# A change to a kernel

A Trainium2 kernel in raw Bass. Each change is traced through the code before it is run; then its result is given, and at the end why.

## The inputs

From the reference program:

~~~python
D_MODEL = 1024
BATCH = 1
SEQ = 512
DEPTH = 2
MEM_LEN = 256
EPS = 1e-6
N_EVEN = (DEPTH + 1) // 2
N_ODD = DEPTH // 2
HEAD_DIM = 64
SWA_Q_HEADS = (D_MODEL // 2) // HEAD_DIM
SWA_KV_HEADS = SWA_Q_HEADS // 4
WINDOW = 128
SWA_Q_COLS = SWA_Q_HEADS * HEAD_DIM
SWA_KV_COLS = SWA_KV_HEADS * HEAD_DIM
SWA_COLS = SWA_Q_COLS + 2 * SWA_KV_COLS
RWKV_HEADS = (D_MODEL // 2) // HEAD_DIM
RWKV_WIDTH = RWKV_HEADS * HEAD_DIM
RWKV_DECAY_RANK = 64
RWKV_A_RANK = 64
RWKV_GATE_RANK = 128
RWKV_COLS = 3 * RWKV_WIDTH + RWKV_DECAY_RANK + RWKV_A_RANK + RWKV_GATE_RANK
RWKV_LN_EPS = 64e-5
EVEN_IN_COLS = SWA_COLS + RWKV_COLS
EVEN_MIX_WIDTH = SWA_Q_COLS + RWKV_WIDTH
GLA_HEADS = 4
GLA_KEY_WIDTH = D_MODEL // 2
GLA_VAL_WIDTH = D_MODEL
GLA_DK = GLA_KEY_WIDTH // GLA_HEADS
GLA_DV = GLA_VAL_WIDTH // GLA_HEADS
GLA_GATE_RANK = 16
GLA_GATE_NORM = 16.0
GLA_CHUNK = 64
ODD_IN_COLS = 2 * GLA_KEY_WIDTH + 2 * GLA_VAL_WIDTH + GLA_GATE_RANK
XA_HEADS = 4
XA_HEAD_DIM = 128
~~~

The reference program's inputs, by name, type and shape:

~~~text
x: float32 [1, 512, 1024]
mem: float32 [1, 256, 1024]
norm_mix: float32 [2, 1024]
norm_xattn: float32 [2, 1024]
norm_moe: float32 [2, 1024]
norm_final: float32 [1024]
ev_w_in: float32 [1, 1024, 2560]
ev_sinks: float32 [1, 8]
ev_mu: float32 [1, 1792]
ev_w0: float32 [1, 512]
ev_w2: float32 [1, 64, 512]
ev_a0: float32 [1, 512]
ev_a2: float32 [1, 64, 512]
ev_g2: float32 [1, 128, 512]
ev_k_k: float32 [1, 512]
ev_k_a: float32 [1, 512]
ev_r_k: float32 [1, 8, 64]
ev_lnx_w: float32 [1, 512]
ev_lnx_b: float32 [1, 512]
ev_w_out: float32 [1, 1024, 1024]
od_w_in: float32 [1, 1024, 3088]
od_gate_up: float32 [1, 16, 512]
od_gate_b: float32 [1, 512]
od_onorm: float32 [1, 256]
od_w_out: float32 [1, 1024, 1024]
mem_norm: float32 [1024]
mem_wk: float32 [1024, 512]
mem_wv: float32 [1024, 512]
xa_wq: float32 [2, 1024, 512]
xa_wo: float32 [2, 512, 1024]
moe_w_group: float32 [2, 1024, 4]
moe_b_group: float32 [2, 4]
moe_w_expert: float32 [2, 1024, 32]
moe_b_expert: float32 [2, 32]
moe_w1: float32 [2, 32, 1024, 512]
moe_w3: float32 [2, 32, 1024, 512]
moe_w2: float32 [2, 32, 512, 1024]
~~~

## The kernel

This version passes the check below. Parts that the changes do not touch are left out, as marked.

~~~python
from contextlib import ExitStack
import concourse.bass as bass
from concourse import mybir
from concourse.alu_op_type import AluOpType as ALU
F32 = mybir.dt.float32
I32 = mybir.dt.int32
U32 = mybir.dt.uint32
ACT = mybir.ActivationFunctionType
AX = mybir.AxisListType
P = 128
SEQ, D, MEM = 512, 1024, 256
KD = D // P
TT = SEQ // P
MT = MEM // P
HD = 64
CH = 128
# ... lines 17 to 23 left out
NEG = -1e30
NG, NE, NX = 4, 8, 32
NR = NG + NX
# ... lines 27 to 33 stand in the diff
PARAMS = {}
NPAR = 0
for _name, _n in (("norm_mix", 16), ("norm_xattn", 16), ("norm_moe", 16), ("norm_final", 8), ("mem_norm", 8),
# ... lines 37 to 40 left out
LOADS = [("ev_kvx", 0), ("ev_q", 2), ("ev_k", 1), ("ev_r", 2), ("ev_v", 0), ("ev_o0", 1), ("ev_o1", 0),
# ... lines 42 to 46 left out
DONE = {"ev_kvx": ("proj_done", 8), "ev_q": ("proj_done", 6), "ev_k": ("proj_done", 12), "ev_r": ("post_v", 2),
        "ev_v": ("proj_done", 20), "ev_o0": ("res_done", 4), "ev_o1": ("res_done", 8),
        "xk": ("proj_done", 24), "xv": ("proj_done", 30), "xq0": ("proj_done", 28), "xo0": ("res_done", 16),
# ... lines 50 to 59 stand in the diff
SCORES = [(1, 0), (1, 1), (0, 0), (0, 1)]
TURN_BANK = (0, 2, 3, 0)
def use_of(name):
    slot, loaded, former = dict(LOADS)[name], 0, None
# ... lines 64 to 69 left out
class Steps:
    def __init__(self, eng, sem):
        self.eng, self.sem, self.n, self.base = eng, sem, 0, 0
    def did(self, ins):
        ins.then_inc(self.sem, 1)
        self.n += 1
    def settle(self):
        self.eng.wait_ge(self.sem, self.base + self.n)
    def then(self, ins):
        self.did(ins)
        self.settle()
    def enter(self, i, per):
        self.outer, self.per = self.base + self.n, per
        self.base, self.n = i * per + self.outer, 0
    def leave(self, trips):
        assert self.n == self.per, (self.n, self.per)
        self.base, self.n = 0, self.outer + trips * self.per
# ... lines 87 to 89 left out
def trunk(nc, a, hrows, out):
    with ExitStack() as ctx:
        KB = 1024
        cursor = [16512]
        def sb(name, shape, dt=F32, at=None):
            size = 4
            for n in shape[1:]:
                size *= n
            if at is None:
                at = cursor[0]
                cursor[0] += -(-size // 32) * 32
            return nc.alloc_sbuf_tensor_at(name, shape, dt, offset=at, align_bytes=4)
        XT = sb("XT", [P, KD, SEQ])
        HT_AT = cursor[0]
        HT = sb("HT", [P, KD, SEQ])
# ... lines 105 to 108 left out
        WORK = cursor[0]
        cursor[0] += 72 * KB
        ident = sb("ident", [P, P])
        ones = sb("ones", [P, P])
        pair = sb("pair", [P, P])
        tri = sb("tri", [P, 2, P])
# ... lines 115 to 118 left out
        bc = sb("bc", [P, 80])
        cst = sb("cst", [P, 2])
        small = sb("small", [P, 10, 8])
        assert cursor[0] <= nc.sbuf_usable_end, cursor[0]
        rs = sb("rs", [P, SEQ], at=WORK + 62 * KB)
        def col(name, k):
            c = PARAMS[name][0] + k
            return par[:, c:c + 1]
# ... lines 127 to 144 left out
        sp = sb("sp", [P, 8, 2 * P], at=S3 + 16 * KB)
# ... lines 146 to 208 left out
        xsq = sb("xsq", [P, KD, SEQ], at=WORK + 24 * KB)
# ... lines 210 to 212 left out
        xq = sb("xq", [P, 4, SEQ], at=WORK + 24 * KB)
# ... lines 214 to 268 stand in the diff
        hs = [sb(f"hs{b}", [P, FF], at=M3 + 12 * KB + 2 * KB * b) for b in range(2)]
        sl = [sb(f"sl{b}", [P, 4, BLK], at=M3 + 16 * KB + KB * b) for b in range(2)]
# ... lines 271 to 273 left out
        ps = ctx.enter_context(nc.psum_tensor("ps", [P, 8, 512], F32))
        s = {n: ctx.enter_context(nc.semaphore(n)) for n in (
# ... lines 276 to 281 left out
            "iv_tl", "iv_tr", "iv_u", "iv_ul", "iv_v", "iv_x", "akv_done", "akv_in", "wt_done", "wt_in", "u_done", "u_in",
# ... lines 283 to 289 stand in the diff
        w_loaded = [ctx.enter_context(nc.semaphore(f"w_loaded{i}")) for i in range(3)]
# ... lines 291 to 293 left out
        def _(sp):
# ... lines 295 to 330 left out
            def up_weights(L, b, e):
                up_half(L, b, e, 0)
                up_half(L, b, e, 1)
            def down_weights(L, b, e):
                sp.dma_start(W4[EXPERT[b] + 2], a["moe_w2"][L][e][0].rearrange("(p k) n -> p k n", p=P)).then_inc(w2_in[b], 16)
            def experts(L, pairs):
# ... lines 337 to 339 left out
                def up(b, i):
                    e = expert(b, i)
                    sp.wait_ge(s["hh_half"], i * 2 + (pairs * 2 + (b + L + 1)))
                    up_half(L, b, e, 0)
                    sp.wait_ge(s["hh_done"], i * 2 + (pairs * 2 + (b + L + 1)))
                    up_half(L, b, e, 1)
                def down(b, i):
# ... lines 347 to 358 stand in the diff
                up(1, 1)
# ... lines 360 to 388 left out
        def _(pool):
# ... lines 390 to 476 left out
            def add_squares(i, squares, width=SEQ):
                acc = squares[:, 0, :]
                for k in range(1, SQUARES_ADDED[i]):
                    pool.wait_ge(s["sq_ready"], KD * i + k + 1)
                    ins = g.tensor_tensor(acc, acc, squares[:, k, :], ALU.add)
                    if k + 1 < SQUARES_ADDED[i]:
                        st.then(ins)
                ins.then_inc(s["sq_added"], 1)
            def odd():
# ... lines 486 to 494 left out
                for c in range(NCH):
# ... lines 496 to 498 left out
                    g.tensor_tensor(yh, yh, grs[:, :, :].unsqueeze(2).broadcast_to([P, 4, 2, CH]), ALU.mult).then_inc(s["g_half"], 1)
                    pool.wait_ge(s["g_half"], c + 1)
# ... lines 501 to 545 stand in the diff
            sc = nc.scalar
            n = {"proj": 0, "norm": 0, "xt": 8}
            act.sem_inc(s["ck_y_in"], 1)
            act.sem_inc(s["y_in"], 1)
# ... lines 550 to 563 left out
            def norm(src, squares, width, early=False):
                for k in range(KD):
                    if early:
                        act.wait_ge(s["xt_ready"], n["xt"] - 7 + k)
                    sc.activation(squares[:, k, :], src[:, k, :], ACT.Square).then_inc(s["sq_ready"], 1)
                n["norm"] += 1
                act.wait_ge(s["sum_ready"], n["norm"])
                if n["norm"] > 1:
                    act.wait_ge(s["h_ready"], 8 * (n["norm"] - 1))
                inverse_root(rs[:, 0:width], ps[:, 7, 0:width], D, 0).then_inc(s["rstd_ready"], 1)
# ... lines 574 to 589 left out
            def even():
# ... lines 591 to 710 left out
                for q in range(4):
                    st.then(sc.activation(memT[:, 2 * q:2 * q + 2, :], ps[:, MEM_BANK[q], :].rearrange("p (k t) -> p k t", k=2), ACT.Copy))
                norm(memT, memN, MEM)
# ... lines 714 to 719 stand in the diff
                off = 4 * (L + 1)
                def exps(h):
                    act.wait_ge(s["sm_max"], off + h + 1)
                    for t in range(TT):
                        q = 4 * (h % 2) + t
                        ins = sc.activation(xp[:, h % 2, t, :], ps[:, 4 + 2 * (h % 2) + t // 2, MEM * (t % 2):MEM * (t % 2) + MEM], ACT.Exp,
                                            bias=snm[:, q:q + 1], scale=P ** -0.5, accum_out=sden[:, q:q + 1])
# ... lines 727 to 750 left out
            def odd():
# ... lines 752 to 773 left out
                with act.Fori(0, NCH) as c:
# ... lines 775 to 778 left out
                    sc.activation(gsq[:, :, :], y, ACT.Square).then_inc(s["g_sq"], 1)
                    sc.activation(HT[:, :, bass.ds(c * CH, CH)], y, ACT.Copy).then_inc(s["g_sq"], 1)
                    act.wait_ge(s["g_sum"], c + 1)
                    act.wait_ge(s["g_out"], c + 1)
# ... lines 783 to 801 stand in the diff
                    act.wait_ge(s["hh_done"], i * 2 + (pairs * 2 + (b + L + 3)))
                    sc.activation(hs[b][:, :].rearrange("p (k q) -> p k q", k=4), ps[:, 2 + b, :].rearrange("p (q k) -> p k q", k=4), ACT.Copy).then_inc(s["hs_in"], 1)
                def gate_hidden(b, i):
                    act.wait_ge(s["hs_turned"], i * 2 + (pairs * 2 + (b + 1)))
                    sc.activation(sl[b][:, :, :], ps[:, 4, :].rearrange("p (f c) -> p f c", f=4)[:, :, 0:BLK], ACT.Silu).then_inc(s["sl_in"], 1)
# ... lines 807 to 836 left out
        def _(pe):
            te = nc.tensor
            n = {"proj": 0, "norm": 0, "xt": 8, "added": 0}
            def mm(o, l, r, first=True, last=True):
                return te.matmul(o, l, r, start=first, stop=last)
# ... lines 842 to 849 left out
            def norm(dst, width):
                pe.wait_ge(s["xt_ready"], n["xt"])
                if n["norm"]:
                    pe.wait_ge(s["rstd_ready"], n["norm"])
                first = SQUARES_ADDED[n["norm"]]
                if first > 1:
                    n["added"] += 1
                    pe.wait_ge(s["sq_added"], n["added"])
                for k in [0] + list(range(first, KD)):
                    if k or first == 1:
                        pe.wait_ge(s["sq_ready"], KD * n["norm"] + k + 1)
                    ins = mm(ps[:, 7, 0:width], ones[:, :], dst[:, k, :], k == 0, k == KD - 1 or first == KD)
                ins.then_inc(s["sum_ready"], 1)
                n["norm"] += 1
            def normed(k):
                pe.wait_ge(s["h_ready"], 8 * (n["norm"] - 1) + k + 1)
# ... lines 866 to 893 left out
            def even():
# ... lines 895 to 1142 left out
                for mt in range(3, KD):
                    half_tile(mt)
                pe.wait_ge(s["post_v"], 2)
# ... lines 1146 to 1151 stand in the diff
                    pe.wait_ge(s["h_ready"], 16)
                    slot = weights("xk")
                    for j in range(4):
                        project(ps[:, n["proj"] % 2, 0:MEM], [(W8[slot][:, k, P * j:P * j + P], memN[:, k, :]) for k in range(KD)])
                slot = weights(f"xq{L}")
                off = 4 * (L + 1)
                base = n["proj"]
# ... lines 1159 to 1210 left out
                pv(2)
# ... lines 1212 to 1219 stand in the diff
                    slot = weights(name)
                    for j in range(4):
                        project(bank(), [(W8[slot][:, k, P * j:P * j + P], HT[:, k, :]) for k in range(KD)],
                                first=name == "od_q" and j == 0)
                for name in ("od_v0", "od_v1"):
                    slot = weights(name)
                    for t in range(TT):
                        project(bank(), [(HT[:, k, t * P:t * P + P], W8[slot][:, k, :]) for k in range(KD)])
                slot = weights("od_gd")
# ... lines 1229 to 1233 left out
                for name in ("od_og0", "od_og1"):
                    slot = weights(name)
# ... lines 1236 to 1266 left out
                pe.wait_ge(s["g_out"], NCH + 1)
# ... lines 1268 to 1280 stand in the diff
                        pe.wait_ge(s["h_taken"], TT * L + t - 1)
                    for k in range(KD):
# ... lines 1283 to 1307 stand in the diff
                        ins = te.transpose(ps[:, k // 4, P * (k % 4):P * (k % 4) + P], xg[:, k * P:k * P + P], ident[:, :])
                    ins.then_inc(s["xg_turned"], 1)
# ... lines 1310 to 1344 left out
                def pair_of_blocks(i, first=False):
# ... lines 1346 to 1350 left out
                    if not first:
                        pe.wait_ge(s["y_in"], i * 2 + (pairs * 2 + 1))
# ... lines 1353 to 1363 stand in the diff
                pe.wait_ge(s["y_in"], (trips + pairs) * 2 + 1)
                pe.wait_ge(s["spread_in"], trips + pairs)
                pe.wait_ge(s["add_in"], (trips + pairs) * 8 + 2)
                pe.sem_inc(s["go"], 1)
# ... lines 1368 to 1390 left out
        def _(dve):
            st = Steps(dve, s["v_step"])
            ve = nc.vector
            n = {"norm": 0, "xt": 8}
            def bcast(ap, shape):
                return ap.broadcast_to(shape)
# ... lines 1397 to 1399 left out
                ve.tensor_copy(XT[:, k, :], ps[:, k, :]).then_inc(s["xt_ready"], 1)
# ... lines 1401 to 1405 left out
            def norm(src, dst, width, gain, first):
                n["norm"] += 1
                dve.wait_ge(s["rstd_ready"], n["norm"])
                for k in range(KD):
                    ve.scalar_tensor_tensor(dst[:, k, :], src[:, k, :], col(gain, first + k), rs[:, 0:width], ALU.mult, ALU.mult).then_inc(s["h_ready"], 1)
# ... lines 1411 to 1415 left out
                    ve.tensor_tensor(XT[:, mt, :], ps[:, 2 + mt % 2, :], XT[:, mt, :], ALU.add).then_inc(s["xt_ready"], 1)
# ... lines 1417 to 1618 left out
            def odd():
# ... lines 1620 to 1643 left out
                with dve.Fori(0, NCH) as c:
                    st.enter(c, 1)
                    dve.wait_ge(s["g_mat"], c + 1)
                    ve.tensor_tensor(gat[:, :, :], ps[:, 1, :].rearrange("p (h t) -> p h t", h=4),
                                     bcast(tri[:, 1, :].unsqueeze(1), [P, 4, CH]), ALU.mult).then_inc(s["g_masked"], 1)
                    dve.wait_ge(s["g_added"], c + 3)
                    st.then(ve.tensor_tensor(gsn[:, :, :], ps[:, 4:6, :].rearrange("p b (h v) -> p (b h) v", h=2), gsn[:, :, :], ALU.add))
                    ve.tensor_tensor(gsn[:, :, :], gsn[:, :, :], bcast(gnext[:, :, bass.ds(c, 1)], [P, 4, 256]), ALU.mult).then_inc(s["g_state"], 1)
# ... lines 1652 to 1750 stand in the diff
                                     sl[b][:, :, :], ALU.mult).then_inc(s["act_in"], 1)
                def pair_of_blocks(i, first=False):
                    gated(0, i)
                    if not first:
                        for k in range(KD):
                            dve.wait_ge(s["added"], i * 8 + (pairs * 8 + (k + 1)))
                            ve.tensor_tensor(XT[:, k, :], ps[:, SUM_BANKS[k % 4], :], XT[:, k, :], ALU.add).then_inc(s["add_in"], 1)
# ... lines 1758 to 1764 stand in the diff
                    pair_of_blocks(i)
                dve.wait_ge(s["add_in"], (trips + pairs) * 8 + 2)
                for k in range(KD):
                    dve.wait_ge(s["added"], (trips + pairs) * 8 + (k + 1))
                    ve.tensor_tensor(XT[:, k, :], ps[:, SUM_BANKS[k % 4], :], XT[:, k, :], ALU.add).then_inc(s["xt_ready"], 1)
# ... lines 1770 to 1798 left out
~~~

## The check

Each version is built for the chip and then run in the instruction-level simulator with its race detector on. The run must end, and the outputs must be finite and agree with the reference within bounds. A version can fail by a data race, a semaphore race, a deadlock, NaN or inf, wrong values, a read of memory that it has not written, or a refusal by the build. The simulator fills memory that was never written with NaN and refuses most reads of bytes that still belong to an earlier tile. The race detector takes semaphore waits and drains, with what follows from them, as order. Queue order serves between TensorE's matmuls and transposes, except in the row-tile case below; on another engine it does not order a compute instruction's write after an earlier compute instruction's read, whatever the distance. It also counts as data races, when nothing orders them, two engines on one PSUM bank and 32-partition quadrant, reads included; two matmuls from different row tiles of one tiling mode into one bank and quadrant; and two Pool instructions in which different Q7 cores both read or both write the same 16 partitions, the cores being counted from each operand's start partition. A wait on an engine's compute instruction covers its earlier compute instructions. Most reads of SBUF or PSUM bytes last written under another tensor's name are refused, padding included.

## Change 1, to the kernel above

~~~diff
--- before.py
+++ after.py
@@ -27,7 +27,7 @@
 BLK = 64
 NBLK = 52
 NPAIR = NBLK // 2
-MIN_TRIPS, MAX_TRIPS = 2 * SEQ // BLK // 2, (2 * SEQ // BLK + NX) // 2
+MIN_TRIPS, MAX_TRIPS = NX // 2, (2 * SEQ // BLK + NX) // 2
 EXPERT = (3, 0)
 FF = 512
 SUM_BANKS = (0, 1, 5, 7)
@@ -50,10 +50,11 @@
         "od_q": ("proj_done", 34), "od_k": ("proj_done", 38), "od_v0": ("proj_done", 42), "od_v1": ("proj_done", 46),
         "od_gd": ("proj_done", 47), "od_og0": ("proj_done", 55), "od_og1": ("proj_done", 59),
         "od_o0": ("res_done", 24), "od_o1": ("res_done", 24), "xq1": ("proj_done", 63), "xo1": ("res_done", 32)}
-PLAN_V = 5
+PLAN_V, PLAN_P = 5, 4
 SCORES_AT, TURN_AT, PV_AT, SUM_AT = (1, 6, 12, 18), (5, 11, 17, 22), (6, 12, 18, 23), (8, 11)
 MEM_BANK = (0, 1, 4, 5)
-SQUARES_ADDED = (1, KD, KD - 1, KD - 1, 4, KD - 1, KD - 1, 4)
+SQUARES_ADDED = (1, KD, KD - 1, 4, KD - 1, 4)
+LOGITS_AT = (3, 5, 7)
 BONUS_BANK = (7, 6, 5, 7)
 GATE_AT = (16, 17, 19, 20)
 LORA_BANK = (2, 3, 4, 5, 6, 7, 2, 3)
@@ -214,55 +215,43 @@
         xo = sb("xo", [P, 4, SEQ], at=WORK + 32 * KB)
         xp = sb("xp", [P, 2, 4, MEM], at=WORK + 40 * KB)
         xpT = [sb(f"xpT{h}", [P, 2, SEQ], at=WORK + (48, 52, 56, 0)[h] * KB) for h in range(4)]
-        wr = sb("wr", [P, KD, NR], at=WORK)
-        hk = sb("hk", [P, TT, D], at=WORK + 4 * KB)
-        lg = sb("lg", [P, TT, NR], at=WORK + 20 * KB)
-        M0 = WORK + 20 * KB + 1024
-        glp = sb("glp", [P, TT, 8], at=M0)
-        g8 = sb("g8", [P, TT, 8], at=M0 + 128)
-        gi8 = sb("gi8", [P, TT, 8], U32, at=M0 + 256)
-        ein = sb("ein", [P, TT, 8], at=M0 + 384)
-        e8 = sb("e8", [P, TT, 8], at=M0 + 512)
-        ei8 = sb("ei8", [P, TT, 8], U32, at=M0 + 640)
-        gidx = sb("gidx", [P, TT], at=M0 + 768)
-        ogh = sb("ogh", [P, TT, 4], at=M0 + 784)
-        gex = sb("gex", [P, TT, 4], at=M0 + 848)
-        pg = sb("pg", [P, TT], at=M0 + 912)
-        dv = sb("dv", [P, TT], at=M0 + 928)
-        ee = sb("ee", [P, TT], at=M0 + 944)
-        gate = sb("gate", [P, TT, 2], at=M0 + 960)
-        eid = sb("eid", [P, TT, 2], at=M0 + 992)
-        M1 = M0 + 1024
-        oh = sb("oh", [P, TT, 2, NX], at=M1)
-        msk = sb("msk", [P, TT, NX], at=M1 + 1024)
-        rk = sb("rk", [P, TT, NX], at=M1 + 1536)
-        cn = sb("cn", [P, NX], at=M1 + 2048)
-        nb = sb("nb", [P, NX], at=M1 + 2176)
-        pend = sb("pend", [P, NX], at=M1 + 2304)
-        pst = sb("pst", [P, NX], at=M1 + 2432)
-        selr = sb("selr", [P, 8], at=M1 + 2560)
-        selp = sb("selp", [P, 8], at=M1 + 2592)
-        rq = sb("rq", [P, 8], at=M1 + 2624)
-        blk = sb("blk", [P, 8], at=M1 + 2656)
-        brk = sb("brk", [P, 8], at=M1 + 2688)
-        idc = sb("idc", [P, 1], I32, at=M1 + 2720)
-        nit = sb("nit", [P, 2], I32, at=M1 + 2752)
-        nitf = sb("nitf", [P, 2], at=M1 + 2760)
-        bei = sb("bei", [P, NBLK], I32, at=M1 + 2816)
-        bef = sb("bef", [P, NBLK], at=M1 + 3072)
-        idx = sb("idx", [P, NPAIR], I32, at=M1 + 3328)
-        slot_gate = sb("slot_gate", [P, NPAIR], at=M1 + 3328 + 256)
-        io = sb("io", [P, SEQ], at=M1 + 4096)
-        M2 = M1 + 4096 + 2048
-        io64 = sb("io64", [P, 8], at=M2)
-        tokid = sb("tokid", [P, TT], at=M2 + 32)
-        rhot = sb("rhot", [P, 8, BLK], at=M2 + 64)
-        bhot = sb("bhot", [P, 8, NBLK], at=M2 + 64 + 2048)
-        cmp = sb("cmp", [P, NBLK * NX], at=M2 + 64 + 4096)
-        bgate = sb("bgate", [P, 8, NBLK], at=M2 + 64 + 4096 + 4 * NBLK * NX)
-        slot_tok = sb("slot_tok", [P, NPAIR], at=M2 + 64 + 4096 + 4 * NBLK * (NX + 8))
+        io = sb("io", [P, SEQ], at=WORK)
+        io64 = sb("io64", [P, 8], at=WORK + 2 * KB)
+        tokid = sb("tokid", [P, TT], at=WORK + 2 * KB + 32)
+        desc = sb("desc", [P, NG], at=WORK + 2 * KB + 64)
+        idc = sb("idc", [P, 1], I32, at=WORK + 2 * KB + 96)
+        wr = sb("wr", [P, KD, NR], at=WORK + 4 * KB)
+        hk = sb("hk", [P, TT, D], at=WORK + 8 * KB)
+        sqm = sb("sqm", [P, 4, SEQ], at=WORK + 24 * KB)
+        LT = sb("LT", [P, SEQ], at=WORK + 62 * KB)
+        mroot = small[:, 9, 0:4]
+        mrs = small[:, 9, 4:8]
+        table = [WORK + 24 * KB]
+        def tab(name, shape, dt=F32):
+            size = 4
+            for n in shape[1:]:
+                size *= n
+            table[0] += -(-size // 32) * 32
+            return sb(name, shape, dt, at=table[0] - -(-size // 32) * 32)
+        lg, lx = tab("lg", [P, TT, NR]), tab("lx", [P, TT, NX])
+        gm, gd = tab("gm", [P, TT]), tab("gd", [P, TT])
+        ogh, gex = tab("ogh", [P, TT, NG]), tab("gex", [P, TT, NG])
+        e8, ei8 = tab("e8", [P, TT, 8]), tab("ei8", [P, TT, 8], U32)
+        pg, dv, ee = tab("pg", [P, TT]), tab("dv", [P, TT]), tab("ee", [P, TT])
+        gate, eid = tab("gate", [P, TT, 2]), tab("eid", [P, TT, 2])
+        oh, msk, nm = tab("oh", [P, TT, 2, NX]), tab("msk", [P, TT, NX]), tab("nm", [P, TT, 2])
+        hot = tab("hot", [P, TT, 2, BLK])
+        ov, ovend, ovst = tab("ov", [P, NX]), tab("ovend", [P, NX]), tab("ovst", [P, NX])
+        selr, selo, rq, rm = tab("selr", [P, 8]), tab("selo", [P, 8]), tab("rq", [P, 8]), tab("rm", [P, 8])
+        blk, brk = tab("blk", [P, 8]), tab("brk", [P, 8])
+        nit, nitf = tab("nit", [P, 2], I32), tab("nitf", [P, 2])
+        bei, bef = tab("bei", [P, NBLK], I32), tab("bef", [P, NBLK])
+        idx = tab("idx", [P, NPAIR], I32)
+        slot_gate, slot_tok = tab("slot_gate", [P, NPAIR]), tab("slot_tok", [P, NPAIR])
+        rhot, comb = tab("rhot", [P, 8, BLK]), tab("comb", [P, 8, 2, NBLK])
+        cmp = tab("cmp", [P, (NBLK - NX) * NX])
         M3 = WORK + 42 * KB
-        assert M2 + 64 + 4096 + 4 * NBLK * (NX + 9) <= M3
+        assert table[0] <= M3
         xg = sb("xg", [P, D], at=M3)
         xgT = sb("xgT", [P, KD, P], at=M3 + 4 * KB)
         ysb = sb("ysb", [P, D], at=M3 + 8 * KB)
@@ -283,7 +272,8 @@
             "g_cs", "g_exp", "g_scaled", "g_copied", "g_turned", "g_tok", "g_mat", "g_masked", "g_y", "g_sq", "g_sum", "g_ln", "g_rs",
             "g_added", "g_state", "g_half", "g_out",
             "mem_in", "mem_turned", "gup_in",
-            "hh_half", "wr_in", "plan_v", "plan_a", "plan_p", "plan_g", "first_in", "slots_in", "h_turned", "h_taken", "h_stored",
+            "hh_half", "wr_in", "mx_in", "mx_sq", "mx_added", "mx_sum", "mx_root", "mx_rs", "logit_done", "lt_in",
+            "plan_v", "plan_a", "plan_p", "plan_g", "slot_hot", "rows_made", "slots_in", "h_turned", "h_taken", "h_stored",
             "xg_turned", "xgT_in", "hh_done", "hs_in", "hs_turned", "sl_in", "act_in", "y_done", "y_in",
             "xg_in", "spread_in", "added", "add_in", "gb_step", "go",
             "f_turned", "f_taken", "out_stored")}
@@ -347,12 +337,9 @@
                     e = expert(b, i)
                     sp.wait_ge(s["y_done"], i * 2 + (pairs * 2 + (b + L + 1)))
                     down_weights(L, b, e)
-                sp.wait_ge(s["first_in"], L + 1)
-                sp.wait_ge(s["plan_p"], 3 * L + 1)
-                e = sp.value_load(bei[0:1, 1:2], min_val=0, max_val=NX - 1)
-                up_weights(L, 1, bass.ds(e, 1))
-                sp.wait_ge(s["xg_in"], pairs * 16 + 16 * (L + 1))
-                down_weights(L, 1, bass.ds(e, 1))
+                sp.wait_ge(s["res_done"], 16 * (L + 1))
+                up_weights(L, 1, slice(1, 2))
+                down_weights(L, 1, slice(1, 2))
                 sp.wait_ge(s["plan_v"], PLAN_V * (L + 1))
                 trips = sp.value_load(nit[0:1, 0:1], min_val=MIN_TRIPS, max_val=MAX_TRIPS)
                 up(0, 1)
@@ -501,45 +488,49 @@
                     g.tensor_tensor(y, y, og[:, :, c * CH:c * CH + CH], ALU.mult).then_inc(s["g_out"], 1)
                     if c + 2 < NCH:
                         copy(c + 2)
-            def moe(L, pairs):
-                pool.wait_ge(s["h_ready"], 8 * (4 + 3 * L))
+            def prepare(L):
+                pool.wait_ge(s["sm_pv"], 8 + 4 * L)
                 st.then(g.iota(io[:, :], pattern=[[1, SEQ]], base=0, channel_multiplier=0, allow_small_or_imprecise_dtypes=True))
                 st.then(g.iota(io64[:, :], pattern=[[64, 8]], base=0, channel_multiplier=0, allow_small_or_imprecise_dtypes=True))
+                st.then(g.iota(desc[:, :], pattern=[[-1, NG]], base=NG, channel_multiplier=0, allow_small_or_imprecise_dtypes=True))
                 g.iota(tokid[:, :], pattern=[[P, TT]], base=1, channel_multiplier=1,
                        allow_small_or_imprecise_dtypes=True).then_inc(s["plan_g"], 1)
-                def gather(column):
-                    st2.then(g.tensor_copy(idc[:, :], column))
+                st.then(g.memset(xg[:, :], 0.0))
+                for k in range(1, KD - 1):
+                    pool.wait_ge(s["mx_sq"], KD * L + k + 1)
+                    g.tensor_tensor(sqm[:, 0, :], sqm[:, 0, :], sqm[:, 1 + (k - 1) % 3, :], ALU.add).then_inc(s["mx_added"], 1)
+                    pool.wait_ge(s["mx_added"], (KD - 2) * L + k)
+            def moe(L, pairs):
+                def gather(column, count):
+                    g.tensor_copy(idc[:, :], column).then_inc(s["gb_step"], 1)
+                    pool.wait_ge(s["gb_step"], count)
                     pool.sem_inc(s["go"], 1)
                     g.indirect_dma_start(out=xg[:, :], out_offset=None, in_=hrows[:, :],
                                          in_offset=bass.IndirectOffsetOnAxis(ap=idc[:, :], axis=0),
                                          bounds_check=SEQ - 1, oob_is_err=False).then_inc(s["xg_in"], 16)
-                st.then(g.memset(xg[:, :], 0.0))
-                st2 = Steps(pool, s["gb_step"])
-                st2.base = pairs + L
                 pool.wait_ge(s["slots_in"], L + 1)
                 pool.wait_ge(s["h_stored"], 16 * TT * (L + 1))
-                gather(idx[:, 0:1])
+                gather(idx[:, 1:2], pairs + 1)
                 pool.wait_ge(s["plan_v"], PLAN_V * (L + 1))
                 trips = pool.value_load(nit[0:1, 0:1], min_val=MIN_TRIPS, max_val=MAX_TRIPS)
-                with pool.Fori(0, trips) as i:
-                    st2.enter(i, 1)
-                    pool.wait_ge(s["xg_in"], (i + (pairs + L + 1)) * 16)
-                    pool.wait_ge(s["xg_turned"], i + (pairs + L + 2))
-                    gather(idx[:, bass.ds(i + 1, 1)])
-                pool.wait_ge(s["xg_in"], (trips + 1 + pairs + L) * 16)
+                with pool.Fori(1, trips) as i:
+                    pool.wait_ge(s["xg_in"], i * 16 + pairs * 16)
+                    pool.wait_ge(s["xg_turned"], i + (pairs + 1))
+                    gather(idx[:, bass.ds(i + 1, 1)], i + (pairs + 1))
+                pool.wait_ge(s["xg_in"], trips * 16 + pairs * 16)
                 pool.sem_inc(s["go"], 1)
                 return trips
             even()
             add_squares(1, memN, MEM)
             add_squares(2, xsq)
+            prepare(0)
+            pairs = moe(0, 0)
             add_squares(3, HT)
-            pairs = moe(0, 0)
-            add_squares(4, HT)
             odd()
-            add_squares(5, xsq)
-            add_squares(6, HT)
+            add_squares(4, xsq)
+            prepare(1)
             moe(1, pairs)
-            add_squares(7, HT)
+            add_squares(5, HT)
         @block.scalar
         def _(act):
             st = Steps(act, s["a_step"])
@@ -714,6 +705,8 @@
                 n["xt"] += 8
             def cross(L):
                 norm(XT, xsq, SEQ, early=True)
+                for o, k, w in ((0, NG, a["moe_w_group"]), (NG, NX, a["moe_w_expert"])):
+                    act.dma_start(wr[:, :, o:o + k], w[L].rearrange("(k p) n -> p k n", p=P)).then_inc(s["wr_in"], 16)
                 if L == 0:
                     for j in range(4):
                         take(mkT[:, j, :], ps[:, n["proj"] % 2, 0:MEM])
@@ -783,19 +776,32 @@
                     inverse_root(grs[:, :, :].rearrange("p h t -> p (h t)"), ps[:, 6, :], 256, 0, s["g_ln"], c + 1).then_inc(s["g_rs"], 1)
                 n["xt"] += 8
             def moe(L, pairs):
-                for o, k, w in ((0, NG, a["moe_w_group"]), (NG, NX, a["moe_w_expert"])):
-                    act.dma_start(wr[:, :, o:o + k], w[L].rearrange("(k p) n -> p k n", p=P)).then_inc(s["wr_in"], 16)
-                norm(XT, HT, SEQ, early=True)
+                for k in range(KD):
+                    act.wait_ge(s["xt_ready"], n["xt"] - 7 + k)
+                    sc.activation(HT[:, k, :], XT[:, k, :], ACT.Copy, scale=col("norm_moe", 8 * L + k)).then_inc(s["mx_in"], 1)
+                    if k >= 4:
+                        act.wait_ge(s["mx_added"], (KD - 2) * L + k - 3)
+                    sc.activation(sqm[:, 0 if k == 0 else 1 + (k - 1) % 3, :], XT[:, k, :], ACT.Square).then_inc(s["mx_sq"], 1)
+                act.wait_ge(s["logit_done"], L + 1)
+                sc.activation(LT[0:NR, :], ps[0:NR, 4, :], ACT.Copy).then_inc(s["lt_in"], 1)
+                act.wait_ge(s["mx_sum"], L + 1)
+                sc.activation(mroot, ps[:, 7, 0:TT], ACT.Sqrt, bias=cst[:, 0:1], scale=1.0 / D).then_inc(s["mx_root"], 1)
+                act.wait_ge(s["mx_rs"], L + 1)
                 for t in range(TT):
                     act.wait_ge(s["h_turned"], TT * L + t + 1)
                     sc.activation(hk[:, t, :].rearrange("p (k q) -> p k q", k=KD),
-                                  ps[:, 2 * (t % 2):2 * (t % 2) + 2, :].rearrange("p b (q k) -> p k (b q)", k=KD), ACT.Copy).then_inc(s["h_taken"], 1)
+                                  ps[:, 2 * (t % 2):2 * (t % 2) + 2, :].rearrange("p b (q k) -> p k (b q)", k=KD), ACT.Copy,
+                                  scale=mrs[:, t:t + 1]).then_inc(s["h_taken"], 1)
                     act.wait_ge(s["h_taken"], TT * L + t + 1)
                     act.dma_start(hrows[t * P:t * P + P, :], hk[:, t, :]).then_inc(s["h_stored"], 16)
                 act.wait_ge(s["plan_v"], PLAN_V * L + 1)
                 sc.activation(gex[:, :, :], gex[:, :, :], ACT.Exp).then_inc(s["plan_a"], 1)
                 act.wait_ge(s["plan_v"], PLAN_V * L + 2)
                 sc.activation(ee[:, :], dv[:, :], ACT.Exp).then_inc(s["plan_a"], 1)
+                for h in range(2):
+                    act.wait_ge(s["rows_made"], 2 * L + h + 1)
+                    ins = sc.activation(xgT[:, 4 * h:4 * h + 4, :], ps[:, h, :].rearrange("p (k c) -> p k c", k=4), ACT.Copy)
+                ins.then_inc(s["xgT_in"], 1)
                 act.wait_ge(s["plan_v"], PLAN_V * (L + 1))
                 trips = act.value_load(nit[0:1, 0:1], min_val=MIN_TRIPS, max_val=MAX_TRIPS)
                 def take_hidden(b, i):
@@ -1146,6 +1152,15 @@
                 pe.wait_ge(s["half_in"], KD)
                 residual(lambda mt: [(W8[slots[mt // 4]][:, k, P * (mt % 4):P * (mt % 4) + P], HT[:, k, :]) for k in range(4, KD)], KD,
                          between=memory)
+            def logits(L, i):
+                if i == 0:
+                    pe.wait_ge(s["wr_in"], 32 * (L + 1))
+                for k in (2 * i, 2 * i + 1):
+                    pe.wait_ge(s["mx_in"], KD * L + k + 1)
+                    r = 64 * (k % 2)
+                    ins = mm(ps[r:r + NR, 4, :], wr[:, k, :], HT[:, k, :], k < 2, k >= KD - 2)
+                if i == 3:
+                    ins.then_inc(s["logit_done"], 1)
             def cross(L):
                 norm(xsq, SEQ)
                 if L == 0:
@@ -1212,8 +1227,11 @@
                 pv(3)
                 wo = weights(f"xo{L}")
                 pe.wait_ge(s["sm_pt"], off + TT)
+                def between(mt):
+                    if mt in LOGITS_AT:
+                        logits(L, LOGITS_AT.index(mt))
                 residual(lambda mt: [(W4[wo][:, k, P * mt:P * mt + P], xo[:, k, :]) for k in range(4)], 4,
-                         ready=lambda k: pe.wait_ge(s["sm_out"], off + k + 1))
+                         ready=lambda k: pe.wait_ge(s["sm_out"], off + k + 1), between=between)
             def odd():
                 norm(HT, SEQ)
                 for name in ("od_q", "od_k"):
@@ -1268,13 +1286,21 @@
                 slots = [weights("od_o0"), weights("od_o1")]
                 residual(lambda mt: [(W8[slots[mt // 4]][:, k, P * (mt % 4):P * (mt % 4) + P], HT[:, k, :]) for k in range(KD)], KD)
             def moe(L, pairs):
-                norm(HT, SEQ)
-                pe.wait_ge(s["wr_in"], 32 * (L + 1))
+                def token_sums(slot, first):
+                    for t in range(TT):
+                        ins = te.matmul(ps[:, 7, t:t + 1], sqm[:, slot, t * P:t * P + P], ones[:, 0:1], start=first and t == 0, stop=False,
+                                        skip_group_check=True)
+                    return ins
+                pe.wait_ge(s["mx_added"], (KD - 2) * (L + 1))
+                token_sums(0, True)
+                logits(L, 3)
+                pe.wait_ge(s["mx_sq"], KD * (L + 1))
+                token_sums(1, False).then_inc(s["mx_sum"], 1)
+                pe.wait_ge(s["lt_in"], 2 * (L + 1))
                 for t in range(TT):
-                    for k in range(KD):
-                        if t == 0:
-                            normed(k)
-                        ins = mm(ps[:, 4, 64 * t:64 * t + NR], HT[:, k, t * P:t * P + P], wr[:, k, :], k == 0, k == KD - 1)
+                    for r in range(2):
+                        h = slice(64 * r, 64 * r + NR)
+                        ins = mm(ps[:, 5 + r, 64 * t:64 * t + NR], LT[h, t * P:t * P + P], ident[h, h])
                 ins.then_inc(s["plan_p"], 1)
                 for t in range(TT):
                     if t >= 2:
@@ -1283,25 +1309,33 @@
                         ins = te.transpose(ps[:, 2 * (t % 2) + k // 4, P * (k % 4):P * (k % 4) + P], HT[:, k, t * P:t * P + P], ident[:, :])
                     ins.then_inc(s["h_turned"], 1)
                 pe.wait_ge(s["plan_v"], PLAN_V * L + 3)
-                for t in range(TT):
-                    for u in range(t + 1):
-                        mm(ps[:, 5, NX * t:NX * t + NX], (tri[:, 0, :] if u == t else ones[:, :]), msk[:, u, :], u == 0, u == t)
+                ins = te.matmul(ps[:, 4, 0:P], tri[:, 0, :], msk[:, :, :].rearrange("p t e -> p (t e)"), start=True, stop=False,
+                                skip_group_check=True)
+                for u in range(TT - 1):
+                    for t in range(u + 1, TT):
+                        ins = te.matmul(ps[:, 4, NX * t:NX * t + NX], ones[:, :], msk[:, u, :], start=False, stop=False, skip_group_check=True)
+                ins.then_inc(s["plan_p"], 1)
                 for u in range(TT):
-                    ins = mm(ps[:, 5, P:P + NX], ones[:, :], msk[:, u, :], u == 0, u == TT - 1)
+                    ins = mm(ps[:, 7, 0:NX], ones[:, :], msk[:, u, :], u == 0, u == TT - 1)
                 ins.then_inc(s["plan_p"], 1)
+                pe.wait_ge(s["h_taken"], TT * (L + 1))
+                pe.wait_ge(s["slot_hot"], L + 1)
+                for k in range(KD):
+                    for t in range(TT):
+                        ins = mm(ps[:, k // 4, P * (k % 4):P * (k % 4) + P], hk[:, t, k * P:k * P + P],
+                                 hot[:, t, :, :].rearrange("p j c -> p (j c)"), t == 0, t == TT - 1)
+                    if k % 4 == 3:
+                        ins.then_inc(s["rows_made"], 1)
                 pe.wait_ge(s["plan_v"], PLAN_V * L + 4)
-                for v, table in enumerate((bhot, bgate)):
-                    for b in range(2):
-                        for i in range(8):
-                            ins = mm(ps[64 * b:64 * b + 64, 6, 32 * v:32 * v + NPAIR], rhot[:, i, :],
-                                     table[:, i, :].rearrange("p (n b) -> p b n", b=2)[:, b, :], i == 0, i == 7)
+                for b in range(2):
+                    for i in range(8):
+                        ins = mm(ps[64 * b:64 * b + 64, 6, 0:2 * NPAIR], rhot[:, i, :],
+                                 comb[:, i, :, :].rearrange("p v (n b) -> p b v n", b=2)[:, b, :, :], i == 0, i == 7)
                 ins.then_inc(s["plan_p"], 1)
-                pe.wait_ge(s["plan_p"], 3 * (L + 1))
+                pe.wait_ge(s["plan_p"], PLAN_P * (L + 1))
                 pe.sem_inc(s["hh_done"], 1)
                 pe.sem_inc(s["hh_half"], 1)
                 pe.sem_inc(s["y_done"], 1)
-                pe.wait_ge(s["plan_v"], PLAN_V * (L + 1))
-                trips = pe.value_load(nit[0:1, 0:1], min_val=MIN_TRIPS, max_val=MAX_TRIPS)
                 def turn_rows(arrived):
                     pe.wait_ge(s["xg_in"], arrived)
                     for k in range(KD):
@@ -1353,11 +1387,12 @@
                         pe.wait_ge(s["spread_in"], i + pairs)
                         add_pair(lambda k: pe.wait_ge(s["add_in"], i * 8 + (pairs * 8 + (k - 1))))
                         pe.wait_ge(s["add_in"], i * 8 + (pairs * 8 + 8))
-                    turn_rows(i * 16 + (pairs * 16 + 16 * (L + 2)))
+                    turn_rows(i * 16 + (pairs * 16 + 16))
                     turn_hidden(1, i)
                     down(0, i)
-                turn_rows(pairs * 16 + 16 * (L + 1))
                 pair_of_blocks(0, first=True)
+                pe.wait_ge(s["plan_v"], PLAN_V * (L + 1))
+                trips = pe.value_load(nit[0:1, 0:1], min_val=MIN_TRIPS, max_val=MAX_TRIPS)
                 with pe.Fori(1, trips) as i:
                     pair_of_blocks(i)
                 down(1, trips - 1)
@@ -1652,99 +1687,105 @@
                     st.leave(NCH)
                 residual()
             def moe(L, pairs):
-                norm(XT, HT, SEQ, "norm_moe", 8 * L)
+                o = 8 + NR * L
+                dve.wait_ge(s["logit_done"], L + 1)
+                ve.tensor_copy(LT[64:64 + NR, :], ps[64:64 + NR, 4, :]).then_inc(s["lt_in"], 1)
+                dve.wait_ge(s["mx_root"], L + 1)
+                ve.reciprocal(mrs, mroot).then_inc(s["mx_rs"], 1)
                 dve.wait_ge(s["plan_g"], L + 1)
-                dve.wait_ge(s["plan_p"], 3 * L + 1)
-                o = 8 + NR * L
-                st.then(ve.memset(glp[:, :, :], NEG))
-                st.then(ve.tensor_tensor(lg[:, :, :], ps[:, 4, 0:256].rearrange("p (t n) -> p t n", t=TT)[:, :, 0:NR],
-                                         bcast(bc[:, o:o + NR].unsqueeze(1), [P, TT, NR]), ALU.add))
-                st.then(ve.tensor_copy(glp[:, :, 0:NG], lg[:, :, 0:NG]))
+                dve.wait_ge(s["mx_rs"], L + 1)
+                dve.wait_ge(s["plan_p"], PLAN_P * L + 1)
+                for r in range(2):
+                    for t in range(TT):
+                        ins = ve.scalar_tensor_tensor(lg[:, t, :], ps[:, 5 + r, 64 * t:64 * t + NR], mrs[:, t:t + 1],
+                                                      lg[:, t, :] if r else bc[:, o:o + NR], ALU.mult, ALU.add)
+                    st.then(ins)
+                groups = lg[:, :, 0:NG]
+                st.then(ve.tensor_reduce(gm[:, :], groups, AX.X, ALU.max))
+                ve.tensor_tensor(gex[:, :, :], groups, bcast(gm[:, :].unsqueeze(2), [P, TT, NG]), ALU.subtract).then_inc(s["plan_v"], 1)
+                st.then(ve.tensor_tensor(ogh[:, :, :], groups, bcast(gm[:, :].unsqueeze(2), [P, TT, NG]), ALU.is_equal))
+                st.then(ve.tensor_tensor(ogh[:, :, :], ogh[:, :, :], bcast(desc[:, :].unsqueeze(1), [P, TT, NG]), ALU.mult))
+                st.then(ve.tensor_reduce(gd[:, :], ogh[:, :, :], AX.X, ALU.max))
+                st.then(ve.tensor_tensor(ogh[:, :, :], ogh[:, :, :], bcast(gd[:, :].unsqueeze(2), [P, TT, NG]), ALU.is_equal))
+                st.then(ve.tensor_scalar(ogh[:, :, :], ogh[:, :, :], -NEG, NEG, ALU.mult, ALU.add))
+                st.then(ve.tensor_tensor(lx[:, :, :].rearrange("p t (g e) -> p t g e", g=NG),
+                                         lg[:, :, NG:NR].rearrange("p t (g e) -> p t g e", g=NG),
+                                         bcast(ogh[:, :, :].unsqueeze(3), [P, TT, NG, NE]), ALU.add))
                 for t in range(TT):
-                    ins = ve.max(g8[:, t, :], glp[:, t, :])
+                    ins = ve.max(e8[:, t, :], lx[:, t, :])
                 st.then(ins)
                 for t in range(TT):
-                    ins = ve.max_index(gi8[:, t, :], g8[:, t, :], glp[:, t, :])
+                    ins = ve.max_index(ei8[:, t, :], e8[:, t, :], lx[:, t, :])
                 st.then(ins)
-                ve.tensor_tensor(gex[:, :, :], lg[:, :, 0:NG], bcast(g8[:, :, 0:1], [P, TT, NG]), ALU.subtract).then_inc(s["plan_v"], 1)
-                st.then(ve.tensor_copy(gidx[:, :].unsqueeze(2), gi8[:, :, 0:1]))
-                st.then(ve.tensor_tensor(ogh[:, :, :], bcast(io[:, 0:NG].unsqueeze(1), [P, TT, NG]),
-                                         bcast(gidx[:, :].unsqueeze(2), [P, TT, NG]), ALU.is_equal))
-                prod = cmp[:, 0:TT * NX].rearrange("p (t e g) -> p t e g", t=TT, e=NE)
-                for g in range(NG):
-                    ins = ve.tensor_tensor(prod[:, :, :, g], lg[:, :, NG + NE * g:NG + NE * g + NE], bcast(ogh[:, :, g:g + 1], [P, TT, NE]), ALU.mult)
-                st.then(ins)
-                st.then(ve.tensor_reduce(ein[:, :, :], prod, AX.X, ALU.add))
-                for t in range(TT):
-                    ins = ve.max(e8[:, t, :], ein[:, t, :])
-                st.then(ins)
-                for t in range(TT):
-                    ins = ve.max_index(ei8[:, t, :], e8[:, t, :], ein[:, t, :])
-                st.then(ins)
-                ve.tensor_tensor(dv[:, :].unsqueeze(2), e8[:, :, 1:2], e8[:, :, 0:1], ALU.subtract).then_inc(s["plan_v"], 1)
                 st.then(ve.tensor_copy(eid[:, :, :], ei8[:, :, 0:2]))
-                st.then(ve.scalar_tensor_tensor(eid[:, :, :], bcast(gidx[:, :].unsqueeze(2), [P, TT, 2]), float(NE), eid[:, :, :], ALU.mult, ALU.add))
                 st.then(ve.tensor_tensor(oh[:, :, :, :].rearrange("p t c e -> p (t c) e"), bcast(io[:, 0:NX].unsqueeze(1), [P, 8, NX]),
                                          bcast(eid[:, :, :].rearrange("p t c -> p (t c)").unsqueeze(2), [P, 8, NX]), ALU.is_equal))
+                ve.tensor_tensor(dv[:, :].unsqueeze(2), e8[:, :, 1:2], e8[:, :, 0:1], ALU.subtract).then_inc(s["plan_v"], 1)
                 ve.tensor_tensor(msk[:, :, :], oh[:, :, 0, :], oh[:, :, 1, :], ALU.add).then_inc(s["plan_v"], 1)
-                dve.wait_ge(s["plan_p"], 3 * L + 2)
-                ve.tensor_copy(rk[:, :, :], ps[:, 5, 0:P].rearrange("p (t e) -> p t e", t=TT))
-                st.then(ve.tensor_copy(cn[:, :], ps[:, 5, P:P + NX]))
-                c8 = cmp[:, 0:NX * 8].rearrange("p (e k) -> p e k", k=8)
-                st.then(ve.tensor_tensor(c8, bcast(cn[:, :].unsqueeze(2), [P, NX, 8]), bcast(io64[:, :].unsqueeze(1), [P, NX, 8]), ALU.is_gt))
-                st.then(ve.tensor_reduce(nb[:, :], c8, AX.X, ALU.add))
-                st.then(ve.tensor_scalar(nb[:, 0:1], nb[:, 0:1], 1.0, None, ALU.max))
-                st.then(ve.tensor_tensor_scan(pend[:, :], ones[:, 0:NX], nb[:, :], 0.0, ALU.mult, ALU.add))
-                st.then(ve.tensor_tensor(pst[:, :], pend[:, :], nb[:, :], ALU.subtract))
-                def experts_of(lo, hi):
-                    ce = cmp[:, 0:(hi - lo) * NX].rearrange("p (b e) -> p b e", e=NX)
-                    st.then(ve.tensor_tensor(ce, bcast(pend[:, :].unsqueeze(1), [P, hi - lo, NX]),
-                                             bcast(io[:, lo:hi].unsqueeze(2), [P, hi - lo, NX]), ALU.is_le))
-                    st.then(ve.tensor_reduce(bef[:, lo:hi], ce, AX.X, ALU.add))
-                    st.then(ve.tensor_scalar(bef[:, lo:hi], bef[:, lo:hi], float(NX - 1), None, ALU.min))
-                    st.then(ve.tensor_copy(bei[:, lo:hi], bef[:, lo:hi]))
-                experts_of(0, 2)
-                dve.sem_inc(s["first_in"], 1)
+                dve.wait_ge(s["plan_v"], PLAN_V * L + 3)
+                st.then(ve.tensor_scalar(nm[:, :, :], msk[:, :, 0:2], -1000.0, 1000.0, ALU.mult, ALU.add))
+                rank = ps[:, 4, 0:P].rearrange("p (t e) -> p t e", t=TT)
+                dve.wait_ge(s["plan_p"], PLAN_P * L + 2)
+                st.then(ve.tensor_tensor(nm[:, :, :], rank[:, :, 0:2], nm[:, :, :], ALU.add))
+                ve.tensor_tensor(hot[:, :, :, :].rearrange("p t j c -> p (t j) c"), bcast(io[:, 0:BLK].unsqueeze(1), [P, 8, BLK]),
+                                 bcast(nm[:, :, :].rearrange("p t j -> p (t j)").unsqueeze(2), [P, 8, BLK]), ALU.is_equal).then_inc(s["slot_hot"], 1)
                 oh8 = oh[:, :, :, :].rearrange("p t c e -> p (t c) e")
                 pe8 = cmp[:, 0:8 * NX].rearrange("p (i e) -> p i e", i=8)
                 for ci in range(2):
-                    ins = ve.tensor_tensor(cmp[:, 0:8 * NX].rearrange("p (t c e) -> p t c e", t=TT, c=2)[:, :, ci, :], oh[:, :, ci, :], rk[:, :, :], ALU.mult)
+                    ins = ve.tensor_tensor(cmp[:, 0:8 * NX].rearrange("p (t c e) -> p t c e", t=TT, c=2)[:, :, ci, :], oh[:, :, ci, :], rank, ALU.mult)
                 st.then(ins)
                 st.then(ve.tensor_reduce(selr[:, :], pe8, AX.X, ALU.add))
-                st.then(ve.tensor_tensor(pe8, oh8, bcast(pst[:, :].unsqueeze(1), [P, 8, NX]), ALU.mult))
-                st.then(ve.tensor_reduce(selp[:, :], pe8, AX.X, ALU.add))
-                r8 = cmp[:, 0:64].rearrange("p (i k) -> p i k", k=8)
-                st.then(ve.tensor_tensor(r8, bcast(selr[:, :].unsqueeze(2), [P, 8, 8]), bcast(io64[:, :].unsqueeze(1), [P, 8, 8]), ALU.is_ge))
-                st.then(ve.tensor_reduce(rq[:, :], r8, AX.X, ALU.add))
-                st.then(ve.tensor_scalar(rq[:, :], rq[:, :], -1.0, None, ALU.add))
-                st.then(ve.tensor_tensor(blk[:, :], selp[:, :], rq[:, :], ALU.add))
-                st.then(ve.scalar_tensor_tensor(brk[:, :], rq[:, :], -float(BLK), selr[:, :], ALU.mult, ALU.add))
-                st.then(ve.tensor_tensor(rhot[:, :, :], bcast(io[:, 0:BLK].unsqueeze(1), [P, 8, BLK]), bcast(brk[:, :].unsqueeze(2), [P, 8, BLK]), ALU.is_equal))
-                st.then(ve.tensor_tensor(bhot[:, :, :], bcast(io[:, 0:NBLK].unsqueeze(1), [P, 8, NBLK]), bcast(blk[:, :].unsqueeze(2), [P, 8, NBLK]), ALU.is_equal))
+                dve.wait_ge(s["plan_p"], PLAN_P * L + 3)
+                c7 = cmp[:, 0:NX * 7].rearrange("p (e k) -> p e k", k=7)
+                st.then(ve.tensor_tensor(c7, bcast(ps[:, 7, 0:NX].unsqueeze(2), [P, NX, 7]), bcast(io64[:, 1:8].unsqueeze(1), [P, NX, 7]), ALU.is_gt))
+                st.then(ve.tensor_reduce(ov[:, :], c7, AX.X, ALU.add))
+                r7 = cmp[:, 0:56].rearrange("p (i k) -> p i k", k=7)
+                st.then(ve.tensor_tensor(r7, bcast(selr[:, :].unsqueeze(2), [P, 8, 7]), bcast(io64[:, 1:8].unsqueeze(1), [P, 8, 7]), ALU.is_ge))
+                ve.tensor_tensor_scan(ovend[:, :], ones[:, 0:NX], ov[:, :], 0.0, ALU.mult, ALU.add)
+                st.then(ve.tensor_reduce(rq[:, :], r7, AX.X, ALU.add))
+                st.then(ve.tensor_tensor(ovst[:, :], ovend[:, :], ov[:, :], ALU.subtract))
+                st.then(ve.tensor_tensor(pe8, oh8, bcast(ovst[:, :].unsqueeze(1), [P, 8, NX]), ALU.mult))
+                st.then(ve.tensor_reduce(selo[:, :], pe8, AX.X, ALU.add))
+                eid8 = eid[:, :, :].rearrange("p t c -> p (t c)")
+                ve.scalar_tensor_tensor(brk[:, :], rq[:, :], -float(BLK), selr[:, :], ALU.mult, ALU.add)
+                ve.tensor_scalar(rm[:, :], rq[:, :], 1.0, None, ALU.min)
+                st.then(ve.scalar_tensor_tensor(selo[:, :], selo[:, :], float(NX - 1), rq[:, :], ALU.add, ALU.add))
+                st.then(ve.tensor_tensor(selo[:, :], selo[:, :], eid8, ALU.subtract))
+                st.then(ve.tensor_tensor(selo[:, :], selo[:, :], rm[:, :], ALU.mult))
+                st.then(ve.tensor_tensor(blk[:, :], selo[:, :], eid8, ALU.add))
+                bhot, bgate = comb[:, :, 0, :], comb[:, :, 1, :]
+                ve.tensor_tensor(rhot[:, :, :], bcast(io[:, 0:BLK].unsqueeze(1), [P, 8, BLK]), bcast(brk[:, :].unsqueeze(2), [P, 8, BLK]), ALU.is_equal)
+                st.then(ve.tensor_tensor(bhot, bcast(io[:, 0:NBLK].unsqueeze(1), [P, 8, NBLK]), bcast(blk[:, :].unsqueeze(2), [P, 8, NBLK]), ALU.is_equal))
                 dve.wait_ge(s["plan_a"], 2 * L + 2)
                 st.then(ve.tensor_reduce(pg[:, :], gex[:, :, :], AX.X, ALU.add))
                 st.then(ve.tensor_scalar(dv[:, :], ee[:, :], 1.0, None, ALU.add))
                 st.then(ve.tensor_tensor(pg[:, :], pg[:, :], dv[:, :], ALU.mult))
                 st.then(ve.reciprocal(gate[:, :, 0:1], pg[:, :].unsqueeze(2)))
                 st.then(ve.tensor_tensor(gate[:, :, 1:2], gate[:, :, 0:1], ee[:, :].unsqueeze(2), ALU.mult))
-                st.then(ve.tensor_tensor(bgate[:, :, :], bhot[:, :, :], bcast(gate[:, :, :].rearrange("p t c -> p (t c)").unsqueeze(2), [P, 8, NBLK]), ALU.mult))
+                st.then(ve.tensor_tensor(bgate, bhot, bcast(gate[:, :, :].rearrange("p t c -> p (t c)").unsqueeze(2), [P, 8, NBLK]), ALU.mult))
                 for t in range(TT):
                     ins = ve.tensor_scalar(bhot[:, 2 * t:2 * t + 2, :], bhot[:, 2 * t:2 * t + 2, :], tokid[:, t:t + 1], None, ALU.mult)
                 ins.then_inc(s["plan_v"], 1)
-                dve.wait_ge(s["plan_p"], 3 * L + 3)
-                st.then(ve.tensor_copy(slot_gate[:, :], ps[:, 6, 32:32 + NPAIR]))
+                more = NBLK - NX
+                ce = cmp[:, 0:more * NX].rearrange("p (b e) -> p b e", e=NX)
+                st.then(ve.tensor_tensor(ce, bcast(ovend[:, :].unsqueeze(1), [P, more, NX]), bcast(io[:, 0:more].unsqueeze(2), [P, more, NX]), ALU.is_le))
+                st.then(ve.tensor_reduce(bef[:, NX:NBLK], ce, AX.X, ALU.add))
+                ve.tensor_copy(bei[:, 0:NX], io[:, 0:NX])
+                st.then(ve.tensor_scalar(bef[:, NX:NBLK], bef[:, NX:NBLK], float(NX - 1), None, ALU.min))
+                ve.tensor_copy(bei[:, NX:NBLK], bef[:, NX:NBLK])
+                st.then(ve.tensor_scalar(cmp[:, 0:8], io[:, 0:8], 2.0, ovend[:, NX - 1:NX], ALU.mult, ALU.is_lt))
+                st.then(ve.tensor_reduce(nitf[:, 0:1], cmp[:, 0:8], AX.X, ALU.add))
+                st.then(ve.tensor_scalar(nitf[:, 0:1], nitf[:, 0:1], float(NX // 2), None, ALU.add))
+                ve.tensor_copy(nit[:, 0:1], nitf[:, 0:1]).then_inc(s["plan_v"], 1)
+                dve.wait_ge(s["plan_p"], PLAN_P * (L + 1))
+                st.then(ve.tensor_copy(slot_gate[:, :], ps[:, 6, NPAIR:2 * NPAIR]))
                 st.then(ve.tensor_scalar(idx[:, :], ps[:, 6, 0:NPAIR], -1.0, None, ALU.add))
                 ve.tensor_copy(slot_tok[:, :], idx[:, :]).then_inc(s["slots_in"], 1)
-                experts_of(2, NBLK)
-                st.then(ve.tensor_scalar(cmp[:, 0:NBLK // 2], io[:, 0:NBLK // 2], 2.0, pend[:, NX - 1:NX], ALU.mult, ALU.is_lt))
-                st.then(ve.tensor_reduce(nitf[:, 0:1], cmp[:, 0:NBLK // 2], AX.X, ALU.add))
-                ve.tensor_copy(nit[:, 0:1], nitf[:, 0:1]).then_inc(s["plan_v"], 1)
                 dve.wait_ge(s["plan_v"], PLAN_V * (L + 1))
                 trips = dve.value_load(nit[0:1, 0:1], min_val=MIN_TRIPS, max_val=MAX_TRIPS)
                 def take_rows(turned):
                     dve.wait_ge(s["xg_turned"], turned)
                     ve.tensor_copy(xgT[:, :, :], ps[:, 0:2, :].rearrange("p b (k c) -> p (b k) c", k=4)).then_inc(s["xgT_in"], 1)
-                take_rows(pairs + (L + 2))
                 def gated(b, i):
                     dve.wait_ge(s["sl_in"], i * 2 + (pairs * 2 + (b + 1)))
                     ve.tensor_tensor(act_[b][:, :, :], ps[:, 4, :].rearrange("p (f c) -> p f c", f=4)[:, :, BLK:2 * BLK],
@@ -1758,7 +1799,7 @@
                     at = slice(0, 1) if first else bass.ds(i, 1)
                     ve.tensor_scalar(spread[:, :], io[:, :], slot_tok[:, at], slot_gate[:, at],
                                      ALU.is_equal, ALU.mult).then_inc(s["spread_in"], 1)
-                    take_rows(i + (pairs + (L + 3)))
+                    take_rows(i + (pairs + 2))
                     gated(1, i)
                 pair_of_blocks(0, first=True)
                 with dve.Fori(1, trips) as i:
~~~

### Trace

1. The diff, in order.
- Constants: MIN_TRIPS 16, PLAN_P=4, six SQUARES_ADDED entries, LOGITS_AT.
- SBUF: io, tokid, desc, idc at WORK; wr at +4 KB, hk at +8 KB, sqm at +24 KB, LT at +62 KB (over rs); mroot/mrs in `small`; a table from +24 KB.
- Semaphores: mx_*, lt_in, slot_hot, rows_made are new.
- SP: expert 1's weights are loaded statically after res_done.
- Pool: prepare() with iotas and square sums; gathers start at idx column 1.
- ScalarE: wr DMAs move to cross; HT, sqm, LT, mroot, pair 0's xgT.
- TensorE: logits inside the residual (bank 4), token sums (7), turned logits (5, 6), ranks (4), counts (7), rows (0, 1), slots (6).
- VectorE: new routing with 32 home blocks plus overflow.

2. Table space. lg 576, lx 512, gm+gd 64, ogh+gex 128, e8+ei8 256, pg/dv/ee 96, gate+eid 64, oh 1024, msk 512, nm 32, hot 2048, ov group 384, sel group 128, blk/brk 64, nit/nitf 64, bei+bef 448, idx 128, slot pair 256, rhot 2048, comb 3328, cmp 2560: 14720 B against 18432. It fits. The largest cmp view is 20*32=640 floats, exactly its size.

3. Norm numbering. Two norms vanish, leaving even, mem, cross 0, odd, cross 1, final. Pool's add_squares indices 1, 2, 3, 4, 5 match entries 8, 7, 4, 7, 4. TensorE, ScalarE and VectorE each drop the MoE norm, so h_ready and sq_ready stay consistent in printed lines.

4. sqm ring. k=1..7 use slots 1,2,3,1,2,3,1. ScalarE at k=4 waits `mx_added` 6L+1 (slot 1 consumed), at k=7 6L+4 (k=4's add, slot 1 again). Pool adds k=1..6, each add waited. TensorE takes slot 0 after 6(L+1) and slot 1 (k=7) after mx_sq 8(L+1). Token sums: t=0 starts and clears bank 7's bits, columns 1..3 overwrite, the second pass accumulates, as the Trainium skill's PSUM page describes.

5. Can logits inside the residual deadlock? mt=3 needs mx_in 0 and 1, hence xt_ready of tiles 0 and 1; mt=5 needs 2, 3; mt=7 needs 4, 5. ScalarE's extra waits reach only Pool, whose prepare needs sm_pv, already passed. No cycle. Outputs start at partitions 0 and 64 with 36 rows: separate quadrants, each group having its own start. The xo readiness waits precede mt=3, so bank 4's score readers are finished.

6. Bank 4 is then read by ScalarE (0:36) and VectorE (64:100): quadrants 0-1 against 2-3, no collision by that PSUM page. TensorE waits lt_in 2(L+1), needing both increments. LT overwrites rs; rs's readers incremented h_ready, which TensorE consumed before logit_done. Rows read from LT are exactly those written.

7. Do the two row tiles share a bank? `ps[:, 5 + r, ...]` puts row 0's in bank 5 and row 64's in bank 6. Later bank 6 writes follow plan_v 4, after VectorE waited on plan_p. Closed.

8. Removed `xt_ready` wait before the transposes into banks 2, 3: mx_sq 8(L+1) comes after ScalarE read XT tile 7 behind xt_ready, so VectorE has read bank 3. HT is complete for the same reason.

9. VectorE writes lg over sqm: it waits plan_p 4L+1, after both token sums and Pool's adds. Its arithmetic: the two halves times mrs plus bias; desc breaks ties to the first group; ogh becomes 0 or -1e30, so max over 32 gives global ids. Masked values are finite.

10. Layout arithmetic. ov counts thresholds 64..448 below cnt, ceil(cnt/64)-1 for a nonempty expert. rq=floor(rank/64). rq=0 gives blk=eid; rq=1 gives ovst+31+1=32+ovst. Overflow is at most 15 blocks, trips=16+ceil(ov/2)≤24, gather column up to 24 of 26, bei up to 47 of 52. Columns of comb: 0:26 token, 26:52 gate, read as such. The moving operand is [2, 26] against a flat 52 output; counts agree, though the builder's view of the ranks is not printed.

11. plan_v: gex, dv, msk, bhot, nit = 5. plan_p: turned logits, ranks, counts, slots = 4. DVE waits for 4L+2, +3 and 4(L+1) match. In-place dv waits plan_a 2L+2. cmp is reused only after a settled reduce; the unsettled scan, brk, rm and rhot are settled by the next st.then.

12. Pair 0 rows. Ranks of experts 0 and 1, plus 1000 where absent, give hot; hk^T times hot gives feature by slot, which is xgT. TensorE waits h_taken 4(L+1) before writing banks 0, 1, and slot_hot before reading hot. rows_made is 2 per layer. ScalarE increments xgT_in once in place of VectorE's first take, keeping trips+1 per layer.

13. Gather counts. One before the loop and trips-1 inside: trips. Loop i=1 waits xg_in 16(pairs+1), the first gather; TensorE's pair 0 waits the same. xg_turned: pool waits pairs+2 at i=1 although pair 0 makes only turn pairs+1. Is this one short? The old code waited 2 for its first turn at L=0 (`take_rows(pairs + (L + 2))`), so the passing base must already hold one from an unprinted increment; then the first turn gives pairs+2. VectorE's `i + (pairs + 2)` fits. At the last trip, pairs+trips+1. gb_step goes pairs+1, then pairs+2 at i=1; layer 1 starts with pairs=trips, consistent.

14. Does dropping TensorE's early plan_v 5 wait expose bank 6? VectorE reads idx and slot_gate there after plan_v 5. It later issues `gated`, whose act_in follows those reads in its own queue; the down product needs that activation. Bank 4's rank reads and bank 7's count read precede plan_v 4, which TensorE awaited. Banks 0, 1 are reused after products of xgT, written by ScalarE's reads of them. The exact down banks are in left-out lines.

15. SP loads expert 1 after res_done 16(L+1): 16 ends xo0, 32 ends xo1. Pair 0's blocks are always experts 0 and 1. Later bei reads follow plan_v 5(L+1), covering the earlier bei copies.

16. io, desc, idc fall on xpT3, whose reader ended at sm_pv 8+4L; xg falls on xp, consumed earlier by then. wr at +4 KB is now loaded during cross; xpT3 ends at +4 KB, and tenants between +4 and +8 KB are in left-out lines.

17. Weighing. Every printed count and bank handover closes. The riskiest new access is the slot read of bank 6 without TensorE's former plan_v wait, closed by the act_in order behind `gated(0, i)`; the rest of the risk is unprinted tenants and the builder's acceptance of the 3-D moving operand. The forecast is a pass.

Verdict before the run: it passes the check (chance of passing: 77 in 100).

### Result

The version failed with a data race.

~~~text
RaceCondition: Single-core race (core 0)
READ(slot_tok_199) without proper synchronization with prior op WRITE(slot_tok_199) which is DVE instruction #433, but this READ is only synchronized with DVE instructions through #432.
Prior Instruction I-6497 : DVE TensorCopy wait:S[v_step]>=155 out=[dt.float32@slot_tok_199_set:[[26, 128], [1, 26]]] in=[dt.int32@idx_197_set:[[26, 128], [1, 26]]]  update:S[slots_in]++1
Current Instruction I-6510 : DVE TensorScalarPtr out=[dt.float32@spread_212_set:[[512, 128], [1, 512]]] in=[dt.float32@io_158_set:[[512, 128], [1, 512]], dt.float32@slot_tok_199_set:[[26, 128], [1, 1]], dt.float32@slot_gate_198_set:[[26, 128], [1, 1]]] op0=AluOpType.is_equal reverse0=False op1=AluOpType.mult reverse1=False apply_transpose=False is_tensor_scalar_addr=False is_scalar_tensor_tensor=False is_tensor_tensor_scan=False negate_second_output=False  update:S[spread_in]++1
~~~

## Trying a fix

The message says that I-6510, the `spread` operation, reads `slot_tok` while ordered only through DVE instruction #432; #433, I-6497, wrote it. I-6497's wait on `v_step` 155 settles the `idx` write before it. Its own increment goes to `slots_in`, which only Pool is seen to await. Formerly `experts_of(2, NBLK)` and the `nit` increment of `plan_v` followed the copy, so those settles and the `plan_v` wait covered it. The change moved the `nit` copy above the slot copies: the fifth `plan_v` increment now precedes #433, and the wait after it proves nothing about `slot_tok`. The removed early `take_rows` leaves `gated(0, i)` between them, which waits on no later VectorE instruction. A repair must make VectorE await #433; `slots_in` already counts it. The unsettled `rhot`, `bei` and `brk` writes are covered by later settles.

~~~diff
--- before.py
+++ after.py
@@ -1782,4 +1782,5 @@
                 st.then(ve.tensor_scalar(idx[:, :], ps[:, 6, 0:NPAIR], -1.0, None, ALU.add))
                 ve.tensor_copy(slot_tok[:, :], idx[:, :]).then_inc(s["slots_in"], 1)
+                dve.wait_ge(s["slots_in"], L + 1)
                 dve.wait_ge(s["plan_v"], PLAN_V * (L + 1))
                 trips = dve.value_load(nit[0:1, 0:1], min_val=MIN_TRIPS, max_val=MAX_TRIPS)
~~~

The wait holds VectorE until the `slot_tok` copy has completed, so every later `spread`, in pair 0 and in the loop, is ordered after it. `slots_in` rises once per layer, as Pool's wait for L + 1 shows, so the count is right for both layers and no deadlock arises. No `v_step` count or space changes. The remaining risk is a second fault behind the first, in pair 0's bank handovers or among unprinted tenants; a pass is more likely. Chance of passing: 77 in 100.

The patched version passed the check.

The run confirms that the added wait removes the reported race and that no second fault shows in the check; the patched version was not run on a chip. The patch cures the fault: the read of `slot_tok` is ordered after its write by a real semaphore wait. It gives up only the overlap of VectorE's next steps with the end of that copy, and no part of the change.

## Why change 1 failed

The rule that decides the case is the check's own: it takes waits and drains as order, so on VectorE queue position alone does not order a read after an earlier write. Before the change, the later settles with the `plan_v` wait, and the early `take_rows`, both stood between the `slot_tok` write and its first reader.

The Trainium skill's page "VectorE: DVE Perf Modes" reports stale scalar operands measured between consecutive instructions, and says that one intervening VectorE instruction removes that. Here `gated(0, i)` intervenes, so likely only the checker objects; this is a measurement, and this kernel was not run on a chip.

The trace in hindsight. Step 14 was too narrow. It asked what TensorE's dropped `plan_v` wait did to bank 6, but not what VectorE's own wait still covered once `nit` was written before `slot_tok`. Step 11 listed the unsettled scan, `brk`, `rm` and `rhot` and omitted `slot_tok`, whose writer has no `st.then`. Step 12 saw ScalarE's `xgT_in` replace VectorE's first take, without noting the lost wait: the removed `take_rows(pairs + (L + 2))` waited for `xg_turned`, which followed Pool's `slots_in` wait.

Step 17's "Every printed count and bank handover closes" looked at counts and banks, not at this SBUF read-after-write on one engine. Its forecast of a pass was wrong, and so was its claim that the rest of the risk lay in unprinted tenants and the builder's acceptance: the deciding lines were printed. Step 14's bank 6 argument itself holds, since both reads there are settled by `st.then`.

To carry over. When a change moves a semaphore's last increment ahead of other writes, or drops a wait, list each write that it no longer covers and find the wait or drain that orders its first reader, a reader in the same VectorE queue included.
